# A change to a kernel

A Trainium2 kernel in Tile for eight cores. Each change is traced through the code before it is run; then its result is given, and at the end why.

## The inputs

From the reference program:

~~~python
D_MODEL = 2048
BATCH = 1
SEQ = 256
DEPTH = 2
N_MIXERS = 2
N_A = (DEPTH + N_MIXERS - 1) // N_MIXERS
N_B = DEPTH // N_MIXERS
EPS = 1e-6
ROPE_THETA = 10000.0
A_HEADS = 16
A_HEAD_DIM = D_MODEL // A_HEADS
A_Q_WIDTH = A_HEADS * A_HEAD_DIM
IDX_HEADS = 16
IDX_DIM = 64
TOPK_MAX = 256
Q_BLOCK = 128
A_OFF_K = A_Q_WIDTH
A_OFF_V = A_OFF_K + A_HEAD_DIM
A_OFF_QI = A_OFF_V + A_HEAD_DIM
A_OFF_KI = A_OFF_QI + IDX_HEADS * IDX_DIM
A_OFF_WI = A_OFF_KI + IDX_DIM
A_IN = A_OFF_WI + IDX_HEADS
B_HEADS = 8
B_V_DIM = D_MODEL // B_HEADS
B_QK_DIM = B_V_DIM // 2
CHUNK = 64
B_OFF_K = B_HEADS * B_QK_DIM
B_OFF_V = 2 * B_HEADS * B_QK_DIM
B_OFF_O = B_OFF_V + B_HEADS * B_V_DIM
B_OFF_G = B_OFF_O + B_HEADS * B_V_DIM
B_IN = B_OFF_G + 2 * B_HEADS
M_INIT = -1e30
D_FF = 5632
CONV_WIDTH = 3
kernel_name = "hybrid_dsa_mlstm_convffn"
_drawn_inputs = setup_float32
def setup_float32(seed: int = 0) -> dict:
    key = jax.random.key(0)
    ks = jax.random.split(key, 20)
    def nrm(k, shape, scale):
        return jax.random.normal(k, shape, jnp.float32) * scale
    x = nrm(ks[0], (BATCH, SEQ, D_MODEL), 1.0)
    a_norm = 1.0 + nrm(ks[1], (N_A, D_MODEL), 0.02)
    a_w_in = nrm(ks[2], (N_A, D_MODEL, A_IN), D_MODEL ** -0.5)
    a_q_gain = 1.0 + nrm(ks[3], (N_A, A_HEAD_DIM), 0.02)
    a_k_gain = 1.0 + nrm(ks[4], (N_A, A_HEAD_DIM), 0.02)
    a_idx_k_gain = 1.0 + nrm(ks[5], (N_A, IDX_DIM), 0.02)
    a_w_out = nrm(ks[6], (N_A, A_Q_WIDTH, D_MODEL), A_Q_WIDTH ** -0.5)
    b_norm = 1.0 + nrm(ks[7], (N_B, D_MODEL), 0.02)
    b_w_in = nrm(ks[8], (N_B, D_MODEL, B_IN), D_MODEL ** -0.5)
    b_gate_bias = jnp.concatenate([nrm(ks[9], (N_B, B_HEADS), 0.1),
                                   3.0 + nrm(ks[10], (N_B, B_HEADS), 0.1)], axis=-1)
    b_head_norm = 1.0 + nrm(ks[11], (N_B, B_HEADS * B_V_DIM), 0.02)
    b_w_out = nrm(ks[12], (N_B, B_HEADS * B_V_DIM, D_MODEL), (B_HEADS * B_V_DIM) ** -0.5)
    f_norm = 1.0 + nrm(ks[13], (DEPTH, D_MODEL), 0.02)
    f_w_up = nrm(ks[14], (DEPTH, D_MODEL, 2 * D_FF), D_MODEL ** -0.5)
    f_conv_w = nrm(ks[15], (DEPTH, CONV_WIDTH, D_FF), CONV_WIDTH ** -0.5)
    f_conv_b = nrm(ks[16], (DEPTH, D_FF), 0.02)
    f_w_down = nrm(ks[17], (DEPTH, D_FF, D_MODEL), D_FF ** -0.5)
    return {"x": x, "a_norm": a_norm, "a_w_in": a_w_in, "a_q_gain": a_q_gain,
            "a_k_gain": a_k_gain, "a_idx_k_gain": a_idx_k_gain, "a_w_out": a_w_out,
            "b_norm": b_norm, "b_w_in": b_w_in, "b_gate_bias": b_gate_bias,
            "b_head_norm": b_head_norm, "b_w_out": b_w_out,
            "f_norm": f_norm, "f_w_up": f_w_up, "f_conv_w": f_conv_w,
            "f_conv_b": f_conv_b, "f_w_down": f_w_down}
def setup_float32(seed=0):
    import zlib
    import numpy as np
    out = dict(_drawn_inputs(seed))
    spreads = {}
    factors = {'a_q_gain': 8.0, 'a_k_gain': 8.0, 'b_norm': 2.98, 'b_head_norm': 6.492, 'f_conv_b': 3.277}
    for name, (base, spread) in spreads.items():
        noise = np.random.default_rng([zlib.crc32(name.encode()), seed]).standard_normal(out[name].shape)
        drawn = base * np.exp(spread * noise) if base else spread * noise
        out[name] = __import__('jax').numpy.asarray(drawn.astype(out[name].dtype))
    for name, factor in factors.items():
        out[name] = (out[name] * factor).astype(out[name].dtype)
    return out
def setup_inputs():
    return {k: jnp.asarray(v).astype(jnp.bfloat16) for k, v in setup_float32(0).items()}
~~~

## The kernel

This version passes the check below. Parts that the changes do not touch are left out, as marked.

~~~python
import contextlib
import ml_dtypes
import numpy as np
import concourse.bass as bass
import concourse.tile as tile
from concourse import mybir
BF = mybir.dt.bfloat16
F32 = mybir.dt.float32
F16 = mybir.dt.float16
I32 = mybir.dt.int32
A = mybir.AluOpType
AF = mybir.ActivationFunctionType
AX = mybir.AxisListType
C8 = ("core_a", "core_b", "hbm")
NEG = -1.0e30
REPL = -3.0e38
EPS = 1e-6
NSEM = 48
def input_shard_spec():
    return {
        "f_conv_w": (None, None, C8),
        "f_conv_b": (None, C8),
        "f_norm": (None, C8),
        "b_norm": (None, C8),
        "b_head_norm": (None, C8),
        "f_w_down": (None, C8, None),
        "a_w_out": (None, None, C8),
        "b_w_out": (None, None, C8),
    }
def _rope(dim):
    inv = (1.0 / (np.float32(10000.0) ** (np.arange(0, dim, 2, dtype=np.float32) / np.float32(dim)))).astype(np.float32)
    ang = np.arange(256, dtype=np.float32)[:, None] * inv[None, :]
    c, s = np.cos(ang).astype(np.float32), np.sin(ang).astype(np.float32)
    cc = np.concatenate([c, c], 1)
    ss = np.concatenate([-s, s], 1)
    both = np.stack([cc, ss])
    return both.reshape(2, 2, 128, dim).transpose(2, 0, 1, 3).reshape(128, -1)
# ... lines 38 to 55 left out
def _core_consts():
    p = np.arange(128)
    a = p % 16
    out = np.zeros((8, 128, 4), np.float32)
    for c in range(8):
        out[c, :, 0] = (a // 8) * 64 + 8 * c + a % 8
        out[c, :, 1] = 16 * c + a
        out[c, :, 2] = p - 8 * c
        out[c, :, 3] = p - 16 * c
    return out.reshape(8 * 128, 4)
def kernel(tc, ins, outs):
    with contextlib.ExitStack() as es:
        _kernel(tc, ins, outs, es)
def _kernel(tc, ins, outs, es):
    nc = tc.nc
    V, S, G, T = nc.vector, nc.scalar, nc.gpsimd, nc.tensor
# ... lines 72 to 77 left out
    K = es.enter_context(tc.sbuf_pool(name="konst", bufs=1))
    W = es.enter_context(tc.sbuf_pool(name="wts", bufs=1))
    X = es.enter_context(tc.sbuf_pool(name="exch", bufs=1))
    Y = es.enter_context(tc.sbuf_pool(name="act", bufs=2))
    Y1 = es.enter_context(tc.sbuf_pool(name="act1", bufs=1))
    pa_cm = tc.sbuf_pool(name="phase_a", bufs=1)
    YA = pa_cm.__enter__()
    PP = es.enter_context(tc.psum_pool(name="pp", bufs=1))
    NB = {"mm": 3, "sm": 3, "ap": 2}
    def psum(shape, dt, name, tag):
        return PP.tile(shape, dt, name=name, tag=tag, bufs=NB[tag])
    es.enter_context(tc.manual_schedule())
    SEG0 = [(0, 64), (64, 64), (128, 128)]
    SEG1 = [(0, 128), (128, 128)]
    q_rx = [X.tile([128, 2, 8, 16], F16, name=f"q_rx{b}") for b in (0, 1)]
    i_rx = [X.tile([128, 8, 16], F32, name=f"i_rx{b}") for b in (0, 1)]
    kv_rx = [X.tile([128, 8, 32], F32, name=f"kv_rx{b}") for b in (0, 1)]
    kw_rx = [X.tile([128, 8, 10], F32, name=f"kw_rx{b}") for b in (0, 1)]
    o_rx = [X.tile([128, 8, 16, n // 8], BF, name=f"o_rx{s}") for s, (_, n) in enumerate(SEG0)]
    m0 = X.tile([128, 8, 2, 128], BF, name="m_rx0")
    hA = [X.tile([128, 8, 2, n], BF, name=f"hA{s}") for s, (_, n) in enumerate(SEG0)]
    hB = [X.tile([128, 8, 2, 128], BF, name=f"hB{b}") for b in (0, 1)]
    hC0 = X.tile([128, 8, 2, 128], BF, name="hC0")
    sA = [X.tile([8, n], F32, name=f"sA{s}") for s, (_, n) in enumerate(SEG0)]
    sB = [X.tile([8, 128], F32, name=f"sB{b}") for b in (0, 1)]
    sC = [X.tile([8, 128], F32, name=f"sC{b}") for b in (0, 1)]
    rA = [[X.tile([128, 8, n], BF, name=f"rA{s}{t}") for t in (0, 1)] for s, (_, n) in enumerate(SEG0)]
    rC0 = [X.tile([128, 8, 128], BF, name=f"rC0{t}") for t in (0, 1)]
# ... lines 106 to 109 left out
    r_rx = [rA, [rC0, rA[2]]]
    hist = []
    def wload(o, i, depth=3):
        ins_ = nc.sync.dma_start(out=o, in_=i)
        if len(hist) >= depth:
            tc.add_manual_dep(
                ins_.ins, hist[-depth].ins.name,
                mybir.DependencyInfo(mybir.DependencyClass.Sync, mybir.DependencyReason.DATA),
                reason="dma queue depth",
            )
        hist.append(ins_)
        return ins_
    x = ins["x"]
    xv = x[0, :, :].rearrange("(b p) f -> p b f", p=128)
    xt = [YA.tile([128, 2048], BF, name="xt0"), W.tile([128, 2048], BF, name="xt1", tag="dn0")]
    rows = YA.tile([24, 128], BF, name="rows")
    cb = K.tile([128, cnp.shape[1]], BF, name="cb")
# ... lines 127 to 134 left out
    aws = [W.tile([128, 4, 426], BF, name=f"w_in{c}", tag=f"dn{c + 1}") for c in range(4)]
# ... lines 136 to 140 left out
    gq = YA.tile([128, 128], BF, name="gq")
    nc.sync.dma_start(out=gq[:], in_=ins["a_q_gain"][0, :].partition_broadcast(128))
    gk = YA.tile([128, 128], BF, name="gk")
    nc.sync.dma_start(out=gk[:], in_=ins["a_k_gain"][0, :].partition_broadcast(128))
    rope_a = YA.tile([128, 2, 2, 128], F32, name="rope_a")
# ... lines 146 to 150 left out
    ccore = K.tile([128, 4], F32, name="ccore")
    nc.sync.dma_start(out=ccore[:], in_=cc_dram[bass.ds(pid * 128, 128), :])
    rope_i = K.tile([128, 2, 2, 64], F32, name="rope_i")
    nc.sync.dma_start(out=rope_i[:].rearrange("p a b c -> p (a b c)"), in_=ri_dram[:, :])
    nc.sync.dma_start(out=cb[:, 128:], in_=c_dram[:, 128:])
    gi = YA.tile([128, 64], BF, name="gi")
# ... lines 157 to 159 left out
    xs = YA.tile([128, 2, 256], BF, name="xs")
    wload(xs[:], xv[:, :, bass.ds(pid * 256, 256)])
    crow = YA.tile([8, 704], BF, name="crow")
    wload(crow[0:6, :], ins["f_conv_w"][:, :, :].rearrange("l t c -> (l t) c"))
    wload(crow[6:8, :], ins["f_conv_b"][:, :])
    hg = YA.tile([128, 256], BF, name="hg")
    wload(hg[:], ins["b_head_norm"][0, :].partition_broadcast(128))
    gbias = YA.tile([128, 16], BF, name="gbias")
    wload(gbias[:], ins["b_gate_bias"][0, :].partition_broadcast(128))
    wo_a = W.tile([128, 16, 256], BF, name="w_o", tag="w_o")
    def load_wo(w, src):
        for k0 in (0, 4, 8, 12):
            wload(w[:, k0 : k0 + 4, :], src[0, k0 * 128 : (k0 + 4) * 128, :].rearrange("(k p) c -> p k c", p=128))
    up_w = {}
    dn_w = {}
    UP_W = (640, 512, 256)
    def load_up(l, rest=None):
        src = ins["f_w_up"][l, :, :].rearrange("(k p) c -> p k c", p=128)
        if not rest:
            up_w[l] = [W.tile([128, 16, w], BF, name=f"up{l}_{c}", tag=f"up{c}") for c, w in enumerate(UP_W)]
        t0, t1, t2 = up_w[l]
        if not rest:
            for k in range(0, 16, 2):
                wload(t0[:, k : k + 2, :], src[:, k : k + 2, bass.ds(pid * 704 + 64, 640)])
        if rest is False:
            return
        for k in range(0, 16, 2):
            if k % 8 == 0:
                wload(t1[:, k : k + 8, 0:64], src[:, k : k + 8, bass.ds(pid * 704, 64)])
            wload(t1[:, k : k + 2, 64:512], src[:, k : k + 2, bass.ds(pid * 704 + 5632, 448)])
        for k in range(0, 16, 4):
            wload(t2[:, k : k + 4, :], src[:, k : k + 4, bass.ds(pid * 704 + 5632 + 448, 256)])
    def up_lhs(l, j, k):
        c, o = (0, j) if j < 5 else (1, j - 5) if j < 9 else (2, j - 9)
        return up_w[l][c][:, k, o * 128 : (o + 1) * 128]
    def load_dn(l):
        dn_w[l] = []
        for c in range(6):
            t = W.tile([128, 2048], BF, name=f"dn{l}_{c}", tag=f"dn{c}")
            n = 128 if c < 5 else 64
            r0 = 64 + c * 128 if c < 5 else 0
            if c == 5:
                G.memset(t[64:128, :], 0.0)
            for h in (0, 1024):
                wload(t[0:n, h : h + 1024], ins["f_w_down"][l, r0 : r0 + n, h : h + 1024])
            dn_w[l].append(t)
    idb, _, _, _, iota, q0c, q1c, _ = [cb[:, a:b] for a, b in coff]
    warm = K.tile([128, 512], BF, name="warm")
    V.memset(warm[:], 0.0)
    eps = K.tile([128, 1], F32, name="eps")
    V.memset(eps[:], EPS)
    def heat(n, w=512):
        ps = psum([128, 512], F32, "heat", "sm")
        for _ in range(n):
            T.matmul(ps[:, 0:w], warm[:, 0:128], warm[:, 0:w], start=True, stop=True)
    NLE, GEL = "natural_log_exp_and_others", "gelu_and_others"
    cur_table = [None]
    def table(name):
        if cur_table[0] != name:
            S.preload_act_table_set(name)
            cur_table[0] = name
    table(NLE)
    heat(8)
    idh = K.tile([128, 128], F16, name="idh")
    V.tensor_copy(idh[:], idb)
    onef = K.tile([128, 128], F32, name="onef")
    V.memset(onef[:], 1.0)
    oneb = K.tile([128, 1], BF, name="oneb")
# ... lines 228 to 230 left out
    gains = K.tile([128, 24], F32, name="gains")
    V.tensor_copy(gains[:, 0:22], gps[:, 0:22])
    def f32_of(i, name):
        a, b = coff[i]
        t = K.tile([128, b - a], F32, name=name)
        G.tensor_copy(t[:], cb[:, a:b])
        return t[:]
    ident = f32_of(0, "identf")
    def tables(gain, name, blocks, pool=None):
        d = gain.shape[1]
        rp = rope_a if d == 128 else rope_i
        gf = YA.tile([128, d], F32, name=f"gf_{name}")
        G.tensor_copy(gf[:], gain)
        ta = YA.tile([128, 2, d], F32, name=f"ta_{name}")
        tb = YA.tile([128, 2, d], F32, name=f"tb_{name}")
# ... lines 246 to 251 left out
    tq = tables(gq[:], "q", (0, 1))
    tk = tables(gk[:], "k", (0, 1))
    cmask = [YA.tile([128, 128], F32, name=f"cmask{b}") for b in (0, 1)]
    tsel = [YA.tile([128, 128], F32, name=f"tsel{b}") for b in (0, 1)]
    cst = {}
    def mid_consts():
        for b in (0, 1):
            V.tensor_scalar(cmask[b][:], iota, ccore[:, b : b + 1], NEG, A.is_gt, A.mult)
            V.tensor_scalar(tsel[b][:], (q0c, q1c)[b], ccore[:, 2 + b : 3 + b], None, A.is_equal)
        cst["ti"] = tables(gi[:], "i", (0, 1))
        cst["sel"] = f32_of(3, "self")
        cst["hm"] = f32_of(7, "hmf")
    def late_consts():
        cst["triu"] = f32_of(1, "triuf")
        cst["cneg"] = f32_of(2, "cnegf")
        tps = psum([128, 6, 8], BF, "tps", "sm")
        for i in range(6):
            n, o = (128, 64 + i * 128) if i < 5 else (64, 0)
            T.transpose(tps[0:n, i, :], crow[0:8, o : o + n], idb[0:8, 0:8])
        V.tensor_copy(taps[:, 0:5, :], tps[:, 0:5, :])
        V.tensor_copy(taps[0:64, 5, :], tps[0:64, 5, :])
        G.tensor_copy(hgf[:], hg[:])
        for j in (0, 1):
            G.tensor_copy(gb2[:, j : j + 1], gbias[:, bass.ds(pidp + 8 * j, 1)])
    taps = K.tile([128, 6, 8], F32, name="taps")
    V.memset(taps[:], 0.0)
    hgf = K.tile([128, 256], F32, name="hgf")
    gb2 = K.tile([128, 2], F32, name="gb2")
    def rsq(dst, src, scale):
        n = src.shape[0]
        table(NLE)
        S.activation(dst, src, AF.Ln, scale=scale, bias=eps[0:n, :])
        S.activation(dst, dst, AF.Exp, scale=-0.5)
    hT = Y1.tile([128, 2, 256], F32, name="hT")
    coll = es.enter_context(tc.collective(replica_groups=[list(range(8))], shared_outs=shared, sems=NSEM))
    sem_i = [0]
    def exchange(dst, src, kind, pat):
        s = coll.sems[sem_i[0]]
        sem_i[0] += 1
        inc = coll.remote_dma_broadcast_einops(dst, src, remote_sem=s, **{kind: pat})
        coll.wait_inc(s, inc, acquire=[dst])
    class Lane:
        def __init__(self, gen, t):
            self.gen, self.t, self.done = gen, t, False
    clock = [0.0]
    lanes = []
    def spawn(gen, delay=0):
        l = Lane(gen, clock[0] + delay)
        lanes.append(l)
        return l
    def step(l):
        try:
            r = next(l.gen)
        except StopIteration:
            l.done = True
            lanes.remove(l)
            return
        l.t = max(l.t, clock[0]) + r
    def pump(until, skip=None):
        while True:
            c = [l for l in lanes if l.t <= until and not l.gen.gi_running]
            if not c:
                break
            l = min(c, key=lambda l: l.t)
            clock[0] = max(clock[0], l.t)
            step(l)
        clock[0] = max(clock[0], until)
    def join(l):
        while not l.done:
            c = [q for q in lanes if not q.gen.gi_running]
            q = min(c, key=lambda q: q.t)
            clock[0] = max(clock[0], q.t)
            step(q)
    def main(gen):
        for dt in gen:
            pump(clock[0] + dt)
    xsq = W.tile([128, 2048], BF, name="xsq", tag="up1")
    xhl1 = W.tile([128, 16, 256], BF, name="xhl1", tag="up2")
    xhi0 = YA.tile([128, 16, 128], F16, name="xhi0")
    xlo0 = W.tile([128, 16, 128], BF, name="xlo0", tag="dn5")
    xhi = lambda b, k: xhl1[:, k, 0:128].bitcast(F16) if b else xhi0[:, k, :]
    xlo = lambda b, k: xhl1[:, k, 128:256] if b else xlo0[:, k, :]
    rs_x = YA.tile([128, 2], F32, name="rs_x")
    def x_prep(b):
        for g in range(4):
            ps = psum([128, 4, 128], BF, "xps", "mm")
            for j in range(4):
                k = 4 * g + j
                T.transpose(ps[:, j, :], xt[b][:, k * 128 : (k + 1) * 128], idb)
            for j in range(4):
                k = 4 * g + j
                S.activation(xhi(b, k), ps[:, j, :], AF.Copy, scale=gains[:, k : k + 1])
                V.scalar_tensor_tensor(xlo(b, k), ps[:, j, :], gains[:, k : k + 1], xhi(b, k), A.mult, A.subtract)
            yield 1050
        xss = YA.tile([128, 2], F32, name=f"xss{b}")
        for h in (0, 1):
            hs = slice(h * 1024, (h + 1) * 1024)
            S.activation(xsq[:, hs], xt[b][:, hs], AF.Square, accum_out=xss[:, h : h + 1])
            yield 200
        sm = YA.tile([128, 1], F32, name=f"xsm{b}")
        V.tensor_tensor(sm[:], xss[:, 0:1], xss[:, 1:2], A.add)
        rsq(rs_x[:, b : b + 1], sm[:], 1.0 / 2048)
    def in_proj_q(b):
        ps = psum([128, 288], F32, "apq", "ap")
        for k in range(16):
            T.matmul(ps[:], xhi(b, k), aws[k // 4][:, k % 4, 0:288], start=(k == 0), stop=(k == 15))
        return ps
    def in_proj_i(b):
        ps = psum([128, 138], F32, "api", "ap")
        for k in range(16):
            w = aws[k // 4][:, k % 4, 288:426]
            T.matmul(ps[:], xhi(b, k), w, start=(k == 0), stop=False)
            T.matmul(ps[:], xlo(b, k), w, start=False, stop=(k == 15))
        return ps
    ow = lambda b, t: t.rearrange("p (f s a) -> p s f a", f=2, s=8) if b == 0 else t.rearrange("p (s f a) -> p s f a", f=2, s=8)
    ov = lambda t: t.rearrange("p s (f a) -> p s f a", f=2)
    def post_q(b, ps):
        rs = rs_x[:, b : b + 1]
        kvs = YA.tile([128, 32], F32, name="kvs")
        S.activation(kvs[:], ps[:, 256:288], AF.Copy, scale=rs)
        exchange(kv_rx[b][:], kvs[:], "repeat", "R p f -> S p R f")
        sq = YA.tile([128, 2, 128], BF, name="qsq")
        qss = YA.tile([128, 2], F32, name="qss")
        for h in (0, 1):
            S.activation(sq[:, h, :], ps[:, h * 128 : (h + 1) * 128], AF.Square, scale=rs, accum_out=qss[:, h : h + 1])
        f = YA.tile([128, 2], F32, name="qf")
        rsq(f[:], qss[:], 1.0 / 128)
        qv = ps[:, 0:256].rearrange("p (h d) -> p h d", h=2)
        bc = lambda t, sl, n: t[:, b, sl].unsqueeze(1).to_broadcast([128, 2, n])
        t1 = YA.tile([128, 2, 128], F32, name="qt1")
        t2 = YA.tile([128, 2, 128], F32, name="qt2")
        qr = YA.tile([128, 2, 128], F16, name="qr")
        lo, hi = slice(0, 64), slice(64, 128)
        V.scalar_tensor_tensor(t1[:], qv, rs, bc(tq[0], slice(0, 128), 128), A.mult, A.mult)
        V.scalar_tensor_tensor(t2[:, :, lo], qv[:, :, hi], rs, bc(tq[1], lo, 64), A.mult, A.mult)
        V.scalar_tensor_tensor(t2[:, :, hi], qv[:, :, lo], rs, bc(tq[1], hi, 64), A.mult, A.mult)
        V.tensor_tensor(t1[:], t1[:], t2[:], A.add)
        yield 1400
        V.tensor_tensor(qr[:], t1[:], f[:].unsqueeze(2).to_broadcast([128, 2, 128]), A.mult)
        yield 400
        tx = YA.tile([128, 8, 2, 16], F16, name="qtx")
        tp = psum([128, 2, 128], F16, "qtp", "sm")
        for h in (0, 1):
            T.transpose(tp[:, h, :], qr[:, h, :], idh[:])
        V.tensor_copy(ov(tx[:, :, 0, :]), ow(b, tp[:, 0, :]))
        S.activation(ov(tx[:, :, 1, :]), ow(b, tp[:, 1, :]), AF.Copy)
        exchange(q_rx[b][:], tx[:], "rearrange", "R p S g a -> S p g R a")
    def post_i(b, ps):
        rs = rs_x[:, b : b + 1]
        kws = YA.tile([128, 10], F32, name="kws")
        S.activation(kws[:], ps[:, 128:138], AF.Copy, scale=rs)
        exchange(kw_rx[b][:], kws[:], "repeat", "R p f -> S p R f")
        tii = YA.tile([128, 8, 16], F32, name="qti")
        i1 = YA.tile([128, 2, 64], F32, name="it1")
        i2 = YA.tile([128, 2, 64], F32, name="it2")
        pv = ps[:, 0:128].rearrange("p (h d) -> p h d", h=2)
        ri = lambda c, sl, n: rope_i[:, c, b, sl].unsqueeze(1).to_broadcast([128, 2, n])
        l, h = slice(0, 32), slice(32, 64)
        V.scalar_tensor_tensor(i1[:], pv, rs, ri(0, slice(0, 64), 64), A.mult, A.mult)
        V.scalar_tensor_tensor(i2[:, :, l], pv[:, :, h], rs, ri(1, l, 32), A.mult, A.mult)
        V.scalar_tensor_tensor(i2[:, :, h], pv[:, :, l], rs, ri(1, h, 32), A.mult, A.mult)
        V.tensor_tensor(i1[:], i1[:], i2[:], A.add)
        yield 1000
        ip = psum([128, 128], F32, "itp", "sm")
        T.transpose(ip[:], i1[:].rearrange("p h d -> p (h d)"), ident)
        V.tensor_copy(ov(tii[:]), ow(b, ip[:]))
        exchange(i_rx[b][:], tii[:], "rearrange", "R p S a -> S p R a")
    kT = YA.tile([128, 256], F16, name="kT")
    kiT = YA.tile([128, 256], F32, name="kiT")
    v_s = YA.tile([128, 2, 128], BF, name="v_s")
    wi_s = YA.tile([128, 2, 16], F32, name="wi_s")
    def keys(b):
        rx = kv_rx[b]
        ss = YA.tile([128, 1], F32, name="kss")
        t0 = YA.tile([128, 4, 32], BF, name="kt0")
        S.activation(t0[:], rx[:, 0:4, :], AF.Square, accum_out=ss[:])
        f = YA.tile([128, 1], F32, name="kf")
        rsq(f[:], ss[:], 1.0 / 128)
        t1 = YA.tile([128, 4, 32], F32, name="kt1")
        t2 = YA.tile([128, 4, 32], F32, name="kt2")
        ko = YA.tile([128, 128], F16, name="ko")
        rr = lambda t: t.rearrange("p (r c) -> p r c", c=32)
        V.tensor_tensor(t1[:], rx[:, 0:4, :], rr(tk[0][:, b, :]), A.mult)
        V.tensor_tensor(t2[:, 0:2, :], rx[:, 2:4, :], rr(tk[1][:, b, 0:64]), A.mult)
        V.tensor_tensor(t2[:, 2:4, :], rx[:, 0:2, :], rr(tk[1][:, b, 64:128]), A.mult)
        V.tensor_tensor(t1[:], t1[:], t2[:], A.add)
        yield 900
        V.tensor_scalar(ko[:], t1[:].rearrange("p r c -> p (r c)"), f[:], None, A.mult)
        S.activation(v_s[:, b, :].rearrange("p (r c) -> p r c", r=4), rx[:, 4:8, :], AF.Copy)
        yield 300
        kp = psum([128, 128], F16, "kkp", "sm")
        T.transpose(kp[:], ko[:], idh[:])
        S.activation(kT[:, b * 128 : (b + 1) * 128], kp[:], AF.Copy)
        yield 400
    def keys_i(b):
        rx = kw_rx[b]
        kw = YA.tile([128, 80], F32, name="kw")
        V.tensor_copy(kw[:].rearrange("p (r c) -> p r c", r=8), rx[:])
        V.tensor_scalar(wi_s[:, b, :], kw[:, 64:80], 1.0 / 32, None, A.mult)
        yield 200
        ss = YA.tile([128, 1], F32, name="kiss")
        t00 = YA.tile([128, 64], BF, name="kt00")
        S.activation(t00[:], kw[:, 0:64], AF.Square, accum_out=ss[:])
        f = YA.tile([128, 1], F32, name="kif")
        rsq(f[:], ss[:], 1.0 / 64)
        ki = YA.tile([128, 2, 64], F32, name="ki")
        u1 = YA.tile([128, 64], F32, name="ku1")
        u2 = YA.tile([128, 64], F32, name="ku2")
        ti = cst["ti"]
        V.tensor_tensor(u1[:], kw[:, 0:64], ti[0][:, b, :], A.mult)
        V.tensor_tensor(u2[:, 0:32], kw[:, 32:64], ti[1][:, b, 0:32], A.mult)
        V.tensor_tensor(u2[:, 32:64], kw[:, 0:32], ti[1][:, b, 32:64], A.mult)
        V.tensor_tensor(u1[:], u1[:], u2[:], A.add)
        yield 800
        V.tensor_scalar(ki[:], u1[:].unsqueeze(1).to_broadcast([128, 2, 64]), f[:], None, A.mult)
        yield 300
        ip = psum([128, 128], F32, "kip", "sm")
        T.transpose(ip[:], ki[:].rearrange("p h d -> p (h d)"), ident)
        V.tensor_copy(kiT[:, b * 128 : (b + 1) * 128], ip[:])
        yield 500
    def logits(b):
        nk = 128 * (b + 1)
        lp = psum([128, 2, 256], F32, "lgp", "sm")
        for g in (0, 1):
            T.matmul(lp[:, g, 0:nk], q_rx[b][:, g, :, :].rearrange("p r a -> p (r a)"), kT[:, 0:nk], start=True, stop=True)
        lg = YA.tile([128, 2, 256], F32, name="lg")
        if b:
            S.activation(lg[:, :, 0:128], lp[:, :, 0:128], AF.Copy)
        d0 = nk - 128
        V.tensor_tensor(lg[:, :, d0:nk], lp[:, :, d0:nk], cmask[b][:].unsqueeze(1).to_broadcast([128, 2, 128]), A.add)
        return lg
    def softmax_pv(b, lg, s, half):
        nk = 128 * (b + 1)
        c = 128.0 ** -0.5
        mx = YA.tile([128, 2], F32, name="smx")
        V.tensor_reduce(mx[:], lg[:, :, 0:nk], AX.X, A.max)
        yield 400 * (b + 1)
        V.tensor_scalar(mx[:], mx[:], -c, None, A.mult)
        pe = YA.tile([128, 2, 256], F32, name="pe")
        sm = YA.tile([128, 2], F32, name="ssm")
        for g in (0, 1):
            table(NLE)
            table(NLE)
            S.activation(pe[:, g, 0:nk], lg[:, g, 0:nk], AF.Exp, scale=c, bias=mx[:, g : g + 1], accum_out=sm[:, g : g + 1])
        yield 800 + 250 * b
        V.reciprocal(sm[:], sm[:])
        yield 200
        pn = YA.tile([128, 2, 256], BF, name="pn")
        V.tensor_tensor(pn[:, :, 0:nk], pe[:, :, 0:nk], sm[:].unsqueeze(2).to_broadcast([128, 2, nk]), A.mult)
        yield 400 * (b + 1)
        tp = psum([128, 2, 2, 128], BF, "ptp", "sm")
        pt = YA.tile([128, 2, 2, 128], BF, name="pt")
        for j in range(b + 1):
            for g in (0, 1):
                T.transpose(tp[:, j, g, :], pn[:, g, j * 128 : (j + 1) * 128], idb)
        V.tensor_copy(pt[:, 0 : b + 1, :, :], tp[:, 0 : b + 1, :, :])
        yield 600
        op = psum([128, 2, 128], F32, "avp", "sm")
        for j in range(b + 1):
            T.matmul(op[:], v_s[:, j, :], pt[:, j, :, :], start=(j == 0), stop=(j == b))
        n = SEG0[s][1] // 8
        osb = YA.tile([128, 8, 2, n], BF, name=f"osb{s}")
        src = op[:].rearrange("p g (r a) -> p r g a", r=8)
        V.tensor_copy(osb[:], src if half is None else src[:, :, :, half * 8 : half * 8 + 8])
        exchange(o_rx[s][:], osb[:].rearrange("p r g a -> p (r g) a"), "repeat", "R p h a -> S p R h a")
        yield 500
    def topk(b, out_):
        nk = 128 * (b + 1)
        wp = psum([128, 16], F32, "wps", "sm")
        T.matmul(wp[:], tsel[b][:], wi_s[:, b, :], start=True, stop=True)
        wq = YA.tile([128, 2], F32, name="wq")
        wt = YA.tile([128, 16], F32, name="wt")
        for g in (0, 1):
            V.tensor_tensor_reduce(wt[:], wp[:], cst["hm"][:, g * 16 : (g + 1) * 16], 1.0, 0.0, A.mult, A.add, wq[:, g : g + 1])
        yield 300
        rel = YA.tile([128, 2, 256], F32, name="rel")
        for g in (0, 1):
            sp = psum([128, 256], F32, "isp", "sm")
            lhs = i_rx[b][g * 64 : (g + 1) * 64, :, :].rearrange("p r a -> p (r a)")
            T.matmul(sp[:, 0:nk], lhs, kiT[g * 64 : (g + 1) * 64, 0:nk], start=True, stop=True)
            V.tensor_scalar(rel[:, g, 0:nk], sp[:, 0:nk], 0.0, wq[:, g : g + 1], A.max, A.mult)
        yield 900 + 400 * b
        scp = psum([128, 256], F32, "scp", "sm")
        for g in (0, 1):
            T.matmul(scp[:, 0:nk], cst["sel"], rel[:, g, 0:nk], start=(g == 0), stop=(g == 1))
        wk = YA.tile([128, 256], F32, name="wk")
        if b:
            S.activation(wk[:, 0:128], scp[:, 0:128], AF.Copy)
        d0 = nk - 128
        V.tensor_tensor(wk[:, d0:nk], scp[:, d0:nk], cmask[b][:], A.add)
        yield 700 + 400 * b
        mx = YA.tile([128, 8], F32, name="mx8")
        for _ in range(8):
            V.max(mx[:], wk[:, 0:nk])
            V.match_replace(wk[:, 0:nk], mx[:], wk[:, 0:nk], REPL)
            yield 660 + 260 * b
        V.tensor_scalar(wk[:, 0:nk], wk[:, 0:nk], -2.0e38, NEG, A.is_gt, A.mult)
        yield 200
        out_.append(wk)
    def xs_prep():
        for t in (0, 1):
            ps = psum([128, 2, 128], BF, "xsp", "sm")
            for b in (0, 1):
                T.transpose(ps[:, b, :], xs[:, b, t * 128 : (t + 1) * 128], idb)
            S.activation(hT[:, t, :], ps[:].rearrange("p b c -> p (b c)"), AF.Copy)
            yield 500
    def hslice(seg):
        return hT[:, :, seg[0] : seg[0] + seg[1]]
    rbs = {}
    def send_h(i, s, seg, gcol, rows_):
        n = seg[1]
        hs = Y.tile([128, 2, 128], BF, name="hs")[:, :, 0:n]
        sq = Y.tile([128, 2, 128], BF, name="hsq")[:, :, 0:n]
        hb = hslice(seg)
        V.tensor_tensor(hs, hb, gains[:, gcol : gcol + 2].unsqueeze(2).to_broadcast([128, 2, n]), A.mult)
        exchange(h_rx[i][s][:], hs, "repeat", "R p t c -> S p R t c")
        S.activation(sq, hb, AF.Square)
        yield 500
        sp = psum([1, 128], F32, "hsp", "sm")
        for t in (0, 1):
            T.matmul(sp[:, 0:n], oneb[:], sq[:, t, :], start=(t == 0), stop=(t == 1))
        sr = Y.tile([1, 128], F32, name="hsr")
        S.activation(sr[:, 0:n], sp[:, 0:n], AF.Copy)
        exchange(s_rx[i][s][:], sr[:, 0:n], "repeat", "R p c -> S (R p) c")
        if rows_:
            rbs[i, s] = spawn(row_rstd(i, s, n), 2600)
        yield 2200
    rbt = {}
    def row_rstd(i, s, n):
        ps = psum([128, 128], F32, "rrp", "sm")
        T.matmul(ps[:, 0:n], onef[0:8, :], s_rx[i][s][:], start=True, stop=True)
        v = Y.tile([128, 128], F32, name="rv")[:, 0:n]
        rsq(v, ps[:, 0:n], 1.0 / 2048)
        rbt[i, s] = v
        yield 500
    def out_proj(seg, w, rhs):
        n = seg[1]
        ps = psum([128, 2, n], F32, "ops", "mm")
        for t in (0, 1):
            for k in range(16):
                T.matmul(ps[:, t, :], w[:, k, t * 128 : (t + 1) * 128], rhs(k), start=(k == 0), stop=(k == 15))
        hb = hslice(seg)
        V.tensor_tensor(hb, ps[:], hb, A.add)
        yield 32 * n / 1.95 + 400
    Gt = [Y1.tile([128, 6, 130], F16, name=f"G{b}") for b in (0, 1)]
# ... lines 597 to 599 left out
    KORD = (0, 1, 5, 2, 3, 4)
    def ffn_up(l, i, s, seg):
        n = seg[1]
        hx = h_rx[i][s]
        g = Gt[gi_[0] % 2]
        gi_[0] += 1
        if seg[0] == 0:
            G.memset(g[:, :, 0:2], 0.0)
        else:
            pg, pn_ = gprev[0]
            G.tensor_copy(g[:, :, 0:2], pg[:, :, pn_ : pn_ + 2])
        gprev[0] = (g, n)
        G.memset(g[64:128, 5, 2 : 2 + n], 0.0)
        vt = Y.tile([128, 6, 128], F16, name="vt")
        G.memset(vt[64:128, 5, 0:n], 0.0)
        ct = Y.tile([128, 6, 128], F16, name="ct")
        at = Y.tile([128, 6, 128], BF, name="at")
        ats[l, s] = at
        gs_ = slice(2, 2 + n)
        def conv(j):
            w = lambda t: taps[:, j, 3 * l + t : 3 * l + t + 1]
            c = ct[:, j, 0:n]
            S.activation(c, g[:, j, 0:n], AF.Identity, scale=w(0), bias=taps[:, j, 6 + l : 7 + l])
            V.scalar_tensor_tensor(c, g[:, j, 1 : 1 + n], w(1), c, A.mult, A.add)
            V.scalar_tensor_tensor(c, g[:, j, 2 : 2 + n], w(2), c, A.mult, A.add)
        for gi2, grp in enumerate(((0, 1, 2, 3), (4, 5, 6, 7), (8, 9, 10))):
            ps = psum([128, 4, n], F32, "ups", "mm")
            for q, j in enumerate(grp):
                for k in range(16):
                    T.matmul(ps[:, q, :], up_lhs(l, j, k), hx[:, k // 2, k % 2, :], start=(k == 0), stop=(k == 15))
                    if k % 8 == 7:
                        yield 8 * n / 1.95
            if (i, s) not in rbt:
                join(rbs[i, s])
            rb = rbt[i, s]
            rbb = lambda m: rb.unsqueeze(1).to_broadcast([128, m, n])
            if gi2 == 0:
                V.tensor_tensor(g[:, 0:4, gs_], ps[:], rbb(4), A.mult)
                table(GEL)
                for j in range(4):
                    conv(j)
                table(GEL)
                S.activation(ct[:, 0:4, 0:n], ct[:, 0:4, 0:n], AF.Gelu)
            elif gi2 == 1:
                V.tensor_tensor(g[:, 4, gs_], ps[:, 0, :], rb, A.mult)
                V.tensor_tensor(g[0:64, 5, gs_], ps[0:64, 1, :], rb[0:64, :], A.mult)
                V.tensor_tensor(vt[0:64, 5, 0:n], ps[64:128, 1, :], rb[64:128, :], A.mult)
                V.tensor_tensor(vt[:, 0:2, 0:n], ps[:, 2:4, :], rbb(2), A.mult)
                V.tensor_tensor(at[:, 0:2, 0:n], ct[:, 0:2, 0:n], vt[:, 0:2, 0:n], A.mult)
                for j in (4, 5):
                    conv(j)
                table(GEL)
                S.activation(ct[:, 4:6, 0:n], ct[:, 4:6, 0:n], AF.Gelu)
                V.tensor_tensor(at[:, 5, 0:n], ct[:, 5, 0:n], vt[:, 5, 0:n], A.mult)
            else:
                V.tensor_tensor(vt[:, 2:5, 0:n], ps[:, 0:3, :], rbb(3), A.mult)
                V.tensor_tensor(at[:, 2:5, 0:n], ct[:, 2:5, 0:n], vt[:, 2:5, 0:n], A.mult)
    def ffn_down(l, s, seg, sums):
        n = seg[1]
        at = ats[l, s]
        for t in (0, 1):
            tx = Y.tile([128, 8, n], BF, name=f"dtx{n}")
            for q in (0, 1):
                ps = psum([128, 4, n], F32, "dps", "mm")
                for c in KORD:
                    for r in range(4):
                        o = ((4 * q + r) * 2 + t) * 128
                        T.matmul(ps[:, r, :], dn_w[l][c][:, o : o + 128], at[:, c, 0:n], start=(c == KORD[0] and r == 0), stop=(c == KORD[-1] and r == 3))
                    yield 4 * n / 1.95
                if q:
                    S.activation(tx[:, 4:8, :], ps[:], AF.Copy)
                else:
                    V.tensor_copy(tx[:, 0:4, :], ps[:])
            exchange(r_rx[l][s][t][:], tx[:], "rearrange", "R p S f -> S p R f")
            sums.append(spawn(ffn_sum(l, s, seg, t), 3200))
    def ffn_sum(l, s, seg, t):
        n = seg[1]
        sm = Y.tile([128, 128], F32, name="fsm")[:, 0:n]
        V.tensor_reduce(sm, r_rx[l][s][t][:].rearrange("p r c -> p c r"), AX.X, A.add)
        hb = hT[:, t, seg[0] : seg[0] + n]
        V.tensor_tensor(hb, hb, sm, A.add)
        yield 1500
    qT = Y1.tile([128, 256], BF, name="m_q")
    kTm = Y1.tile([128, 256], BF, name="m_k")
    vm = Y1.tile([128, 2, 257], BF, name="m_v")
    lfs = Y1.tile([128, 2], F32, name="m_lf")
    gB0 = Y1.tile([128, 128], F32, name="m_gB")
    M0 = Y1.tile([128, 1], F32, name="m_M0")
    ybl = []
    def open_b():
        pa_cm.__exit__(None, None, None)
        ybl.append(es.enter_context(tc.sbuf_pool(name="phase_b", bufs=2)))
    def load_b():
        bw = ybl[0].tile([128, 16, 784], BF, name="w_in_b", bufs=1)
# ... lines 694 to 700 left out
        bg = ybl[0].tile([128, 16, 2], BF, name="bg", bufs=1)
        bo = W.tile([128, 16, 256], BF, name="w_o_b", tag="w_o")
        load_wo(bo, ins["b_w_out"])
        return bw, bg, bo
    def own_gates(bw, bg):
        for j in (0, 1):
            G.tensor_copy(bg[:, :, j : j + 1], bw[:, :, bass.ds(pidp + (768 + 8 * j), 1)])
    def b_mixer(b, bw, bg):
        YB = ybl[0]
# ... lines 710 to 712 left out
        col = lambda nm, w=1: YB.tile([128, w], F32, name=nm)
# ... lines 714 to 718 left out
        ps = psum([128, 2, 128], F32, "bqk", "ap")
# ... lines 720 to 725 left out
        rs = col("rs")
# ... lines 727 to 757 left out
        dg = YB.tile([128, 128], F32, name="dg")
# ... lines 759 to 765 left out
        D = YB.tile([128, 256], F32, name="D")
# ... lines 767 to 786 left out
        st = YB.tile([128, 256], BF, name="st")
# ... lines 788 to 792 left out
        go = YB.tile([128, 256], F32, name="go")
# ... lines 794 to 798 left out
        sT = YB.tile([128, 2, 128], BF, name="sT")
# ... lines 800 to 815 left out
        nsq = YB.tile([128, 256], BF, name="nsq")
# ... lines 817 to 822 left out
        ho = YB.tile([128, 256], BF, name="ho")
# ... lines 824 to 828 left out
        hot = YB.tile([128, 2, 128], BF, name="hot")
        V.tensor_copy(hot[:], tp[:])
        exchange(m_dst[b], hot[:].rearrange("p t c -> p (t c)"), "repeat", "R p c -> S p R c")
        yield 3300
    m_dst = [m0[:].rearrange("p r t c -> p r (t c)"), o_rx[2][:].rearrange("p r h a -> p r (h a)")]
    m_rhs = lambda b: (lambda k: m_dst[b][:, k // 2, (k % 2) * 128 : (k % 2) * 128 + 128])
    o_rhs = lambda s: (lambda k: o_rx[s][:, :, k, :])
    def finish(b):
        fs = Y.tile([128, 256], BF, name="fs")
        tp = psum([128, 2, 128], F32, "fsp", "sm")
        for t in (0, 1):
            T.transpose(tp[:, t, :], hT[:, t, b * 128 : (b + 1) * 128], ident)
        V.tensor_copy(fs[:], tp[:].rearrange("p t c -> p (t c)"))
        fr = hB[b][:].rearrange("p r t c -> p r (t c)")
        exchange(fr, fs[:], "repeat", "R p c -> S p R c")
        nc.sync.dma_start(out=out[0, b * 128 : (b + 1) * 128, :], in_=hB[b][:].rearrange("p r t c -> p (r t c)"))
        yield 100
    load_wo(wo_a, ins["a_w_out"])
    load_up(0, False)
    ev = {}
    def lane0():
        yield 4500
        yield from x_prep(0)
        pq = in_proj_q(0)
        yield 900
        yield from post_q(0, pq)
        mid_consts()
        ev["i"] = spawn(lane0i(), 300)
        yield 1200
        yield from keys(0)
        yield 500
        ev["lg0"] = logits(0)
        yield 500
        yield from softmax_pv(0, ev["lg0"], 0, 0)
        ev["sm0"] = True
        yield 2400
        yield from xs_prep()
        yield from out_proj(SEG0[0], wo_a, o_rhs(0))
        yield from send_h(0, 0, SEG0[0], 16, True)
    def lane0i():
        pi = in_proj_i(0)
        yield 1800
        yield from post_i(0, pi)
        ev["x1"] = spawn(lane1(), 0)
        yield 1000
        yield from keys_i(0)
        yield 300
        o = []
        yield from topk(0, o)
        while "sm0" not in ev:
            yield 200
        lg = ev["lg0"]
        V.tensor_tensor(lg[:, :, 0:128], lg[:, :, 0:128], o[0][:, 0:128].unsqueeze(1).to_broadcast([128, 2, 128]), A.add)
        yield 300
        yield from softmax_pv(0, lg, 1, 1)
        ev["sm1"] = True
        yield 2400
        yield from out_proj(SEG0[1], wo_a, o_rhs(1))
        yield from send_h(0, 1, SEG0[1], 16, True)
    def lane1():
        yield 2000
        yield from x_prep(1)
        pq = in_proj_q(1)
        yield 2400
        yield from post_q(1, pq)
        pi = in_proj_i(1)
        load_up(0, True)
        load_dn(0)
        yield 2300
        yield from post_i(1, pi)
        yield 500
        yield from keys(1)
        yield 300
        yield from keys_i(1)
        o = []
        while "sm1" not in ev:
            yield 200
        yield from topk(1, o)
        lg = logits(1)
        yield 900
        V.tensor_tensor(lg[:], lg[:], o[0][:].unsqueeze(1).to_broadcast([128, 2, 256]), A.add)
        yield 600
        yield from softmax_pv(1, lg, 2, None)
        yield 3000
        yield from out_proj(SEG0[2], wo_a, o_rhs(2))
        yield from send_h(0, 2, SEG0[2], 16, True)
    L0 = spawn(lane0())
    join(L0)
    late_consts()
    main(ffn_up(0, 0, 0, SEG0[0]))
    join(ev["i"])
    main(ffn_up(0, 0, 1, SEG0[1]))
    sums = []
    main(ffn_down(0, 0, SEG0[0], sums))
    main(ffn_down(0, 1, SEG0[1], sums))
    join(ev["x1"])
    open_b()
    bw, bg, bo = load_b()
    def chain(b, sums_):
        for l in sums_:
            while not l.done:
                yield 200
        yield from send_h(1, b, SEG1[b], 20, False)
        yield 800
        if b == 0:
            own_gates(bw, bg)
        yield from b_mixer(b, bw, bg)
        yield from out_proj(SEG1[b], bo, m_rhs(b))
        yield from send_h(2, b, SEG1[b], 18, True)
    B0 = spawn(chain(0, sums))
    main(ffn_up(0, 0, 2, SEG0[2]))
    load_up(1)
    sums = []
    main(ffn_down(0, 2, SEG0[2], sums))
    load_dn(1)
    B1 = spawn(chain(1, sums))
    join(B0)
    main(ffn_up(1, 2, 0, SEG1[0]))
    sums = []
    main(ffn_down(1, 0, SEG1[0], sums))
    def tail(b, sums_):
        for l in sums_:
            while not l.done:
                yield 200
        yield from finish(b)
# ... lines 954 to 956 left out
    sums = []
# ... lines 958 to 961 left out
~~~

## The check

Each version is built for the chip and then run in the instruction-level simulator with its race detector on. The run must end, and the outputs must be finite and agree with the reference within bounds. A version can fail by a data race, a semaphore race, a deadlock, NaN or inf, wrong values, a read of memory that it has not written, or a refusal by the build. The simulator fills memory that was never written with NaN and refuses most reads of bytes that still belong to an earlier tile. Tile gives a tile its slot at its first write; tiles of one tag take their slots in the order in which the code first writes them, while other ready work may be reordered; a deadlock over slots is found when the kernel is built.

## Change 1, to the kernel above

~~~diff
--- before.py
+++ after.py
@@ -192,22 +192,23 @@
     def up_lhs(l, j, k):
         c, o = (0, j) if j < 5 else (1, j - 5) if j < 9 else (2, j - 9)
         return up_w[l][c][:, k, o * 128 : (o + 1) * 128]
+    dn5 = W.tile([128, 2048], BF, name="dn5", tag="dn5")
     def load_dn(l):
         dn_w[l] = []
-        for c in range(6):
-            t = W.tile([128, 2048], BF, name=f"dn{l}_{c}", tag=f"dn{c}")
+        for c in (0, 1, 5, 2, 3, 4):
+            t = dn5 if c == 5 else W.tile([128, 2048], BF, name=f"dn{l}_{c}", tag=f"dn{c}")
             n = 128 if c < 5 else 64
             r0 = 64 + c * 128 if c < 5 else 0
-            if c == 5:
-                G.memset(t[64:128, :], 0.0)
             for h in (0, 1024):
                 wload(t[0:n, h : h + 1024], ins["f_w_down"][l, r0 : r0 + n, h : h + 1024])
-            dn_w[l].append(t)
+            dn_w[l].append((c, t))
+        dn_w[l] = [t for _, t in sorted(dn_w[l], key=lambda q: q[0])]
     idb, _, _, _, iota, q0c, q1c, _ = [cb[:, a:b] for a, b in coff]
     warm = K.tile([128, 512], BF, name="warm")
     V.memset(warm[:], 0.0)
     eps = K.tile([128, 1], F32, name="eps")
     V.memset(eps[:], EPS)
+    G.memset(dn5[64:128, :], 0.0)
     def heat(n, w=512):
         ps = psum([128, 512], F32, "heat", "sm")
         for _ in range(n):
@@ -325,13 +326,22 @@
     def main(gen):
         for dt in gen:
             pump(clock[0] + dt)
-    xsq = W.tile([128, 2048], BF, name="xsq", tag="up1")
-    xhl1 = W.tile([128, 16, 256], BF, name="xhl1", tag="up2")
     xhi0 = YA.tile([128, 16, 128], F16, name="xhi0")
-    xlo0 = W.tile([128, 16, 128], BF, name="xlo0", tag="dn5")
-    xhi = lambda b, k: xhl1[:, k, 0:128].bitcast(F16) if b else xhi0[:, k, :]
-    xlo = lambda b, k: xhl1[:, k, 128:256] if b else xlo0[:, k, :]
+    xlo0 = hB[0][:].rearrange("p r t c -> p (r t) c")
+    xhi = lambda k: xhi0[:, k, :]
+    xlo = lambda k: xlo0[:, k, :]
     rs_x = YA.tile([128, 2], F32, name="rs_x")
+    def x_sq(b):
+        xss = YA.tile([128, 2], F32, name=f"xss{b}")
+        for h in (0, 1):
+            hs = slice(h * 1024, (h + 1) * 1024)
+            junk = rC0[h][:].rearrange("p r c -> p (r c)")
+            V.tensor_tensor_reduce(junk, xt[b][:, hs], xt[b][:, hs], 1.0, 0.0, A.mult, A.add, xss[:, h : h + 1])
+            yield 1100
+        sm = YA.tile([128, 1], F32, name=f"xsm{b}")
+        V.tensor_tensor(sm[:], xss[:, 0:1], xss[:, 1:2], A.add)
+        xsm[b] = sm
+    xsm = {}
     def x_prep(b):
         for g in range(4):
             ps = psum([128, 4, 128], BF, "xps", "mm")
@@ -340,28 +350,22 @@
                 T.transpose(ps[:, j, :], xt[b][:, k * 128 : (k + 1) * 128], idb)
             for j in range(4):
                 k = 4 * g + j
-                S.activation(xhi(b, k), ps[:, j, :], AF.Copy, scale=gains[:, k : k + 1])
-                V.scalar_tensor_tensor(xlo(b, k), ps[:, j, :], gains[:, k : k + 1], xhi(b, k), A.mult, A.subtract)
+                S.activation(xhi(k), ps[:, j, :], AF.Copy, scale=gains[:, k : k + 1])
+            for j in range(4):
+                k = 4 * g + j
+                V.scalar_tensor_tensor(xlo(k), ps[:, j, :], gains[:, k : k + 1], xhi(k), A.mult, A.subtract)
             yield 1050
-        xss = YA.tile([128, 2], F32, name=f"xss{b}")
-        for h in (0, 1):
-            hs = slice(h * 1024, (h + 1) * 1024)
-            S.activation(xsq[:, hs], xt[b][:, hs], AF.Square, accum_out=xss[:, h : h + 1])
-            yield 200
-        sm = YA.tile([128, 1], F32, name=f"xsm{b}")
-        V.tensor_tensor(sm[:], xss[:, 0:1], xss[:, 1:2], A.add)
-        rsq(rs_x[:, b : b + 1], sm[:], 1.0 / 2048)
     def in_proj_q(b):
         ps = psum([128, 288], F32, "apq", "ap")
         for k in range(16):
-            T.matmul(ps[:], xhi(b, k), aws[k // 4][:, k % 4, 0:288], start=(k == 0), stop=(k == 15))
+            T.matmul(ps[:], xhi(k), aws[k // 4][:, k % 4, 0:288], start=(k == 0), stop=(k == 15))
         return ps
     def in_proj_i(b):
         ps = psum([128, 138], F32, "api", "ap")
         for k in range(16):
             w = aws[k // 4][:, k % 4, 288:426]
-            T.matmul(ps[:], xhi(b, k), w, start=(k == 0), stop=False)
-            T.matmul(ps[:], xlo(b, k), w, start=False, stop=(k == 15))
+            T.matmul(ps[:], xhi(k), w, start=(k == 0), stop=False)
+            T.matmul(ps[:], xlo(k), w, start=False, stop=(k == 15))
         return ps
     ow = lambda b, t: t.rearrange("p (f s a) -> p s f a", f=2, s=8) if b == 0 else t.rearrange("p (s f a) -> p s f a", f=2, s=8)
     ov = lambda t: t.rearrange("p s (f a) -> p s f a", f=2)
@@ -370,21 +374,22 @@
         kvs = YA.tile([128, 32], F32, name="kvs")
         S.activation(kvs[:], ps[:, 256:288], AF.Copy, scale=rs)
         exchange(kv_rx[b][:], kvs[:], "repeat", "R p f -> S p R f")
-        sq = YA.tile([128, 2, 128], BF, name="qsq")
+        qe = YA.tile([128, 2, 128], F32, name="qe")
+        S.activation(qe[:], ps[:, 0:256].rearrange("p (h d) -> p h d", h=2), AF.Copy, scale=rs)
+        sq = rA[2][0][:, 0:2, :]
         qss = YA.tile([128, 2], F32, name="qss")
         for h in (0, 1):
-            S.activation(sq[:, h, :], ps[:, h * 128 : (h + 1) * 128], AF.Square, scale=rs, accum_out=qss[:, h : h + 1])
+            S.activation(sq[:, h, :], qe[:, h, :], AF.Square, accum_out=qss[:, h : h + 1])
         f = YA.tile([128, 2], F32, name="qf")
         rsq(f[:], qss[:], 1.0 / 128)
-        qv = ps[:, 0:256].rearrange("p (h d) -> p h d", h=2)
         bc = lambda t, sl, n: t[:, b, sl].unsqueeze(1).to_broadcast([128, 2, n])
         t1 = YA.tile([128, 2, 128], F32, name="qt1")
         t2 = YA.tile([128, 2, 128], F32, name="qt2")
         qr = YA.tile([128, 2, 128], F16, name="qr")
         lo, hi = slice(0, 64), slice(64, 128)
-        V.scalar_tensor_tensor(t1[:], qv, rs, bc(tq[0], slice(0, 128), 128), A.mult, A.mult)
-        V.scalar_tensor_tensor(t2[:, :, lo], qv[:, :, hi], rs, bc(tq[1], lo, 64), A.mult, A.mult)
-        V.scalar_tensor_tensor(t2[:, :, hi], qv[:, :, lo], rs, bc(tq[1], hi, 64), A.mult, A.mult)
+        V.tensor_tensor(t1[:], qe[:], bc(tq[0], slice(0, 128), 128), A.mult)
+        V.tensor_tensor(t2[:, :, lo], qe[:, :, hi], bc(tq[1], lo, 64), A.mult)
+        V.tensor_tensor(t2[:, :, hi], qe[:, :, lo], bc(tq[1], hi, 64), A.mult)
         V.tensor_tensor(t1[:], t1[:], t2[:], A.add)
         yield 1400
         V.tensor_tensor(qr[:], t1[:], f[:].unsqueeze(2).to_broadcast([128, 2, 128]), A.mult)
@@ -657,21 +662,41 @@
     def ffn_down(l, s, seg, sums):
         n = seg[1]
         at = ats[l, s]
-        for t in (0, 1):
-            tx = Y.tile([128, 8, n], BF, name=f"dtx{n}")
-            for q in (0, 1):
-                ps = psum([128, 4, n], F32, "dps", "mm")
-                for c in KORD:
-                    for r in range(4):
-                        o = ((4 * q + r) * 2 + t) * 128
-                        T.matmul(ps[:, r, :], dn_w[l][c][:, o : o + 128], at[:, c, 0:n], start=(c == KORD[0] and r == 0), stop=(c == KORD[-1] and r == 3))
-                    yield 4 * n / 1.95
-                if q:
-                    S.activation(tx[:, 4:8, :], ps[:], AF.Copy)
-                else:
-                    V.tensor_copy(tx[:, 0:4, :], ps[:])
-            exchange(r_rx[l][s][t][:], tx[:], "rearrange", "R p S f -> S p R f")
-            sums.append(spawn(ffn_sum(l, s, seg, t), 3200))
+        R = 512 // n
+        grp = [(t, q) for t in (0, 1) for q in range(8 // R)]
+        pss, txs = {}, {}
+        early = KORD[:3]
+        def part(g, cs):
+            t, q = g
+            if g not in pss:
+                pss[g] = psum([128, R, n], F32, "dps", "mm")
+            ps = pss[g]
+            for c in cs:
+                for r in range(R):
+                    o = ((R * q + r) * 2 + t) * 128
+                    T.matmul(ps[:, r, :], dn_w[l][c][:, o : o + 128], at[:, c, 0:n], start=(c == KORD[0] and r == 0), stop=(c == KORD[-1] and r == R - 1))
+                yield 512 / 1.95
+        def close(g):
+            t, q = g
+            if q == 0:
+                txs[t] = Y.tile([128, 8, n], BF, name=f"dtx{n}")
+            tx = txs[t]
+            if R == 8:
+                S.activation(tx[:, 0:4, :], pss[g][:, 0:4, :], AF.Copy)
+                V.tensor_copy(tx[:, 4:8, :], pss[g][:, 4:8, :])
+            elif q:
+                S.activation(tx[:, 4:8, :], pss[g][:], AF.Copy)
+            else:
+                V.tensor_copy(tx[:, 0:4, :], pss[g][:])
+            if q == 8 // R - 1:
+                exchange(r_rx[l][s][t][:], tx[:], "rearrange", "R p S f -> S p R f")
+                sums.append(spawn(ffn_sum(l, s, seg, t), 3400))
+        yield from part(grp[0], early)
+        for i, g in enumerate(grp):
+            if i + 1 < len(grp):
+                yield from part(grp[i + 1], early)
+            yield from part(g, KORD[3:])
+            close(g)
     def ffn_sum(l, s, seg, t):
         n = seg[1]
         sm = Y.tile([128, 128], F32, name="fsm")[:, 0:n]
@@ -844,35 +869,39 @@
         nc.sync.dma_start(out=out[0, b * 128 : (b + 1) * 128, :], in_=hB[b][:].rearrange("p r t c -> p (r t c)"))
         yield 100
     load_wo(wo_a, ins["a_w_out"])
-    load_up(0, False)
+    load_up(0)
     ev = {}
     def lane0():
         yield 4500
+        spawn(x_sq(0), 0)
+        yield 10
         yield from x_prep(0)
         pq = in_proj_q(0)
-        yield 900
+        rsq(rs_x[:, 0:1], xsm[0][:], 1.0 / 2048)
+        yield 2400
+        pi = in_proj_i(0)
+        ev["i"] = spawn(lane0i(pi), 2450)
         yield from post_q(0, pq)
+        yield 100
         mid_consts()
-        ev["i"] = spawn(lane0i(), 300)
-        yield 1200
+        yield 1300
         yield from keys(0)
         yield 500
         ev["lg0"] = logits(0)
-        yield 500
+        yield 700
         yield from softmax_pv(0, ev["lg0"], 0, 0)
         ev["sm0"] = True
-        yield 2400
+        yield 500
         yield from xs_prep()
+        yield 1900
         yield from out_proj(SEG0[0], wo_a, o_rhs(0))
         yield from send_h(0, 0, SEG0[0], 16, True)
-    def lane0i():
-        pi = in_proj_i(0)
-        yield 1800
+    def lane0i(pi):
         yield from post_i(0, pi)
         ev["x1"] = spawn(lane1(), 0)
-        yield 1000
+        yield 2500
         yield from keys_i(0)
-        yield 300
+        yield 700
         o = []
         yield from topk(0, o)
         while "sm0" not in ev:
@@ -882,44 +911,45 @@
         yield 300
         yield from softmax_pv(0, lg, 1, 1)
         ev["sm1"] = True
-        yield 2400
+        yield 3400
         yield from out_proj(SEG0[1], wo_a, o_rhs(1))
         yield from send_h(0, 1, SEG0[1], 16, True)
     def lane1():
-        yield 2000
         yield from x_prep(1)
+        spawn(x_sq(1), 0)
+        yield 1300
         pq = in_proj_q(1)
         yield 2400
+        rsq(rs_x[:, 1:2], xsm[1][:], 1.0 / 2048)
+        pi = in_proj_i(1)
+        load_dn(0)
         yield from post_q(1, pq)
-        pi = in_proj_i(1)
-        load_up(0, True)
-        load_dn(0)
-        yield 2300
         yield from post_i(1, pi)
         yield 500
         yield from keys(1)
         yield 300
         yield from keys_i(1)
+        late_consts()
+        yield 300
         o = []
+        yield from topk(1, o)
         while "sm1" not in ev:
             yield 200
-        yield from topk(1, o)
         lg = logits(1)
         yield 900
         V.tensor_tensor(lg[:], lg[:], o[0][:].unsqueeze(1).to_broadcast([128, 2, 256]), A.add)
         yield 600
         yield from softmax_pv(1, lg, 2, None)
-        yield 3000
+        yield 3400
         yield from out_proj(SEG0[2], wo_a, o_rhs(2))
         yield from send_h(0, 2, SEG0[2], 16, True)
     L0 = spawn(lane0())
     join(L0)
-    late_consts()
+    sums = []
     main(ffn_up(0, 0, 0, SEG0[0]))
+    main(ffn_down(0, 0, SEG0[0], sums))
     join(ev["i"])
     main(ffn_up(0, 0, 1, SEG0[1]))
-    sums = []
-    main(ffn_down(0, 0, SEG0[0], sums))
     main(ffn_down(0, 1, SEG0[1], sums))
     join(ev["x1"])
     open_b()
~~~

### Trace

1. The diff, hunk by hunk.
 - `load_dn`: one persistent `dn5` (tag dn5), zeroed once in partitions 64–127; the load order becomes 0,1,5,2,3,4, then a sort.
 - x scratch: `xsq`, `xhl1` and the W tile `xlo0` go. `xlo0` becomes a view of `hB[0]`, and `xhi0` serves both blocks. `x_sq` on VectorE writes junk into `rC0[h]`.
 - `x_prep`, `in_proj_*`: the block index is dropped and the square sum is removed.
 - `post_q`: new `qe` (F32), and `sq` lies in `rA[2][0]`.
 - `ffn_down`: two PSUM groups (tag mm) are interleaved, with R = 512/n.
 - Lanes: `load_up(0)` runs whole and early; `in_proj_i`, `load_dn`, `late_consts`, `topk(1)` and `ffn_down(0,0)` move.

2. `dn5`. Does every row hold data before it is read? `G.memset(dn5[64:128, :], 0.0)` precedes all lanes, and `wload(t[0:n, ...])` with n = 64 fills rows 0–63. Layer 1 refills rows 0–63 after `main(ffn_down(0, 2, ...))` is traced, so the WAR is on one tile and tracked. Nothing writes the zero rows again. The sort on `q[0]` restores index c, so `dn_w[l][5]` is `dn5`. No other tile now carries tag dn5, so that slot never turns over.

3. The clock decides emission order, so lane 0 is run by hand. It steps at 0, then 4500 (spawns `x_sq(0)`), 4510, 5560, 6610, 7660 for the four `x_prep` groups, and 8710 for `in_proj_q(0)` and `rsq(rs_x[:, 0:1], xsm[0][:], ...)`. `x_sq(0)` steps at 4500, 5600 and 6700, where `xsm[b] = sm` is set. 6700 precedes 8710, so the key exists.

4. Lane 0 onward: 11110 `in_proj_i(0)`, lane0i spawned for 13560; `post_q(0)` 11110–12910; `mid_consts` 13010; `keys(0)` 14310–15910; `logits(0)` 16410; softmax 17110–20010; `xs_prep` 20510–21510; `out_proj` 23410; `send_h` 24860 and 25360 (`row_rstd` due 27960); end 27560.

5. Lane0i: `post_i(0)` 13560–14560, lane 1 spawned at 14560, `keys_i(0)` 17060–18860, `topk(0)` 19560–26940, second softmax 27240–30140 (`sm1`), `out_proj(SEG0[1])` 33540. `cst["ti"]` and `cst["sel"]` exist since 13010.

6. Lane 1: `x_prep(1)` groups at 14560, 15610, 16660, 17710; `x_sq(1)` at 18760, 19860, 20960; `in_proj_q(1)` 20060; 22460 does `rsq` from `xsm[1]` (set at 20960), `in_proj_i(1)` and `load_dn(0)`; `post_q(1)` to 24260; `post_i(1)` to 25260; `keys(1)` 25760–27360; `keys_i(1)` 27660, 27860, 28660, 28960, 29460. `late_consts()` is traced at 29460.

7. Do the convolutions of `ffn_up(0, 0, 0, ...)` read `taps` while it is still the zeros of `V.memset(taps[:], 0.0)`? Main starts at 27560. With n = 64 group 0 yields 8 times `8 * n / 1.95` = 262.6, ending at 29660.5, and each yield pumps lanes up to its time. `late_consts` at 29460 therefore falls in the eighth pump, before `conv(j)` is traced. The margin is 200 units of a deterministic Python clock, so it does not depend on hardware timing. The `taps` reads come after the real writes.

8. Does `dn_w[0]` exist at the earlier `ffn_down(0, 0, ...)`? It is set at 22460; that call starts near 27560 + 22·262.6 = 33336. It exists. Its sends add lanes to the `sums` now created before the first `ffn_up`, so chain 0 still receives all four.

9. Slots dn0–dn4. `load_dn(0)` first writes dn0 (xt1) and dn1–dn4 (aws). The last readers of xt1 are `x_prep(1)` at 17710 and `x_sq(1)` at 19860; of aws, `in_proj_i(1)`, traced just before `load_dn(0)`. No later read remains, so there is neither a stale read nor a slot cycle.

10. Shared `xhi0`/`xlo0`. Block 1 writes from 14560; block 0's readers `in_proj_q(0)` and `in_proj_i(0)` were traced at 8710 and 11110. WAR is tracked. Shape: `hB[0]` is [128,8,2,128] BF, and `p (r t) c` gives [128,16,128], indexed by k.

11. Can a peer's write into `hB[0]` meet a local `xlo` read? The unseen lines 106–109 bind `h_rx`; the name suggests that `send_h(1, 0, ...)` fills it. A peer reaches that send only after `ffn_sum` has taken `r_rx[0][0]` and `r_rx[0][1]` from all cores. This core sends those after its `ffn_down` matmuls, which follow `in_proj_i(1)` (22460) on TensorE. The Trainium skill states that matmuls start and complete in program order, so the local reads are finished. If the binding were different, `finish` is later still.

12. `rC0[h]` junk: VectorE writes at 19860 at the latest, and the peers' layer-1 send needs this core's much later layer-1 traffic. `rA[2][0][:, 0:2, :]` is [128,2,128] BF; ScalarE writes it at 22460 for block 1. A peer writes `r_rx[0][2]` only after receiving this core's third-segment `o_rx`, `h_rx` and `s_rx`, all of which descend from `q_rx[1]`, made from `f`, whose `rsq` follows those squares in ScalarE's FIFO. Neither scratch is read locally.

13. Operands. `tensor_tensor_reduce` has the argument form `topk` uses, with an F32 accumulator and SBUF inputs. `qe` is SBUF F32 written by ScalarE with scale `rs`; squaring it gives the same sums as before, and the three rope products need no further `rs`. Phase A grows by 1024 − 512 bytes; with left-out allocations the total cannot be formed.

14. `ffn_down`, n = 64: R = 8, groups (0,0) and (1,0), each [128,8,64] F32 = 2048 bytes, one bank. Column offsets run to (7·2+1)·128 = 1920. `start` holds for c = 0, r = 0 only; it clears that bank's bits, the remaining seven regions overwrite, then c = 1,5,2,3,4 accumulate; `stop` at c = 4, r = 7. The interleaved groups sit in different tiles, hence banks. With n = 128: R = 4, four groups; `txs[t]` is made at q = 0 and sent at q = 1.

15. `close` for R = 8 lets ScalarE and VectorE read one bank. Is that a collision? The accesses are in one tensor, where Tile orders same-bank pairs of two engines. No conflict.

16. Slots of tag mm, 3 in all. Live across yields: g and g+1. `out_proj` and `xps` write and read before their yield. At 33540 the order is g0, ops, g1; no fourth is needed before a close. For n = 128, g2 follows the close of g0. b_mixer is partly left out and cannot be counted. Tag ap: pq0, pi0, pq1, pi1; post_i(0)'s reads (13560) precede pi1 (22460).

17. Single-buffer phase A tiles: `topk(1)` starts at 29760, after `topk(0)`'s `wk` was added into `lg` at 26940. `logits(1)` waits for `sm1`, after the exp reads of the old `lg`. `crow`, `hg` and `gbias` are read at 29460, before `open_b`.

18. Weighing: no fault was found. The riskiest access is the read of `taps`, closed by 29460 against 29660; next is `hB[0]`, closed by the chain in step 11. What remains is the unseen space total and the unseen lines. The forecast is that the version will pass.

Verdict before the run: it passes the check (chance of passing: 82 in 100).

### Result

The version passed the check.

## Why change 1 passed

A near version read memory that it had not written, or went out of bounds:

~~~text
concourse.bass_interp.WorkerFailure: Worker process crashed during simulation: 2 (exit code 1), 4 (exit code 1), 5 (exit code 1), 6 (exit code 1), 7 (exit code 1)
Worker 2 raised RuntimeError: Attempt to read data for sbuf tensor hT_265 (id: 79) accessed memory that's uninitialized
(The other workers' errors are in this exception's `raised`, and on stderr.)
~~~

From that version to this one:

~~~diff
--- before.py
+++ after.py
@@ -892,5 +892,7 @@
         yield from softmax_pv(0, ev["lg0"], 0, 0)
         ev["sm0"] = True
-        yield 3400
+        yield 500
+        yield from xs_prep()
+        yield 1900
         yield from out_proj(SEG0[0], wo_a, o_rhs(0))
         yield from send_h(0, 0, SEG0[0], 16, True)
@@ -924,5 +926,4 @@
         yield from post_q(1, pq)
         yield from post_i(1, pi)
-        yield from xs_prep()
         yield 500
         yield from keys(1)
~~~

The place most easily broken is the first write of `hT`. The `hT` tile has no memset in the printed code; its first write is `S.activation(hT[:, t, :], ps[:].rearrange("p b c -> p (b c)"), AF.Copy)` in `xs_prep`, and `out_proj` reads it through `V.tensor_tensor(hb, ps[:], hb, A.add)`. Dependencies follow the order in which the lanes are traced, so a read traced before the write has no writer to wait for.

In this version `lane0` runs `yield from xs_prep()` before its own `out_proj(SEG0[0], ...)`. One generator's order keeps this right whatever the delays, and `xs_prep` fills both halves in all 256 columns, so the later segments, whose `out_proj` calls the lane clock puts at 33540 and after, are covered too.

The near version put `xs_prep()` in `lane1`, after `post_i(1, pi)`, while `lane0` went from `yield 3400` straight to `out_proj`. By the trace's clock, `post_i(1)` ends at 25260, whereas `lane0` would reach `out_proj` at 20010 + 3400 = 23410. The add then read unwritten `hT`, which the message names: "sbuf tensor hT_265 ... accessed memory that's uninitialized". The reading instruction is not named; `out_proj`'s add in `lane0` is the first read of `hT` in the tracing order of the printed code. The deciding rule, tracing order, comes from the code; the refusal of unwritten bytes comes from the message.

The trace in hindsight. The forecast was right, but the `hT` order was never closed as a risk: step 4 lists `xs_prep` at 20510–21510 and `out_proj` at 23410 without drawing it out. The nearest decided risk was step 7, the `taps` order, 29460 against 29660.

Step 5 recounts: "`topk(0)` 19560–26940". Its yields are 300, 900, 700, eight of 660 and 200, 7380 in all; 19560 + 7380 = 26940, so the sum holds, and so does `sm1` at 30140.

Step 14's "Column offsets run to (7·2+1)·128 = 1920" also recounts.

Steps 11 and 13 rest on left-out lines (the `h_rx` binding, the space total); the pass settles that it builds and that the detector saw no race there. It settles nothing on a chip.

To carry over. When a generator-scheduled kernel moves a buffer's initial fill between lanes, check on the lane clock that the fill is traced before every lane's first read.
